# A change to a kernel

A Trainium2 kernel in Tile. Each change is traced through the code before it is run; then its result is given, and at the end why.

## The inputs

From the reference program:

~~~python
D_MODEL = 1024
BATCH = 1
SEQ = 4096
DEPTH = 1
DEC_BATCH = 1
DEC_SEQ = 1024
PAST_LEN = 128
N_MEM = 256
HEAD_DIM = 64
D_HY = 384
N_ATT_HEADS = 6
D_ATT = N_ATT_HEADS * HEAD_DIM
N_MEM_HEADS = 4
D_MEM = N_MEM_HEADS * HEAD_DIM
D_MIX = D_HY + D_ATT + D_MEM
D_IN = 3 * D_HY + 3 * D_ATT + D_MEM + D_MIX
FILTER_BANDS = 16
FILTER_EMB = 1 + 2 * FILTER_BANDS
FILTER_HIDDEN = 64
DECAY_TARGET = 1e-2
FAST_DECAY_PCT = 0.3
SLOW_DECAY_PCT = 1.5
DILATED_CONFIGS = ((128, 1), (512, 4), (2048, 16))
N_BUCKETS = 32
MAX_DISTANCE = 1024
RMS_EPS = 1e-6
NEG_INF = -1e30
kernel_name = 'hymba_hyena_dilated_memxattn_encoder'
_drawn_inputs = setup_inputs
def setup_inputs(seed: int = 0) -> dict:
    key = jax.random.key(seed)
    ks = jax.random.split(key, 24)
    f32 = jnp.float32
    nrm = lambda k, shape, s: jax.random.normal(k, shape, f32) * s
    gain = lambda k, shape: 1.0 + 0.02 * jax.random.normal(k, shape, f32)
    return {
        'x_prompt': jax.random.normal(ks[0], (BATCH, SEQ, D_MODEL), f32),
        'x_sample': jax.random.normal(ks[1], (DEC_BATCH, DEC_SEQ, D_MODEL), f32),
        'mem_prompt': jax.random.normal(ks[2], (BATCH, N_MEM, D_MODEL), f32),
        'mem_sample': jax.random.normal(ks[3], (DEC_BATCH, N_MEM, D_MODEL), f32),
        'norm_in': gain(ks[4], (DEPTH, D_MODEL)),
        'w_in': nrm(ks[5], (DEPTH, D_MODEL, D_IN), D_MODEL ** -0.5),
        'hy_conv_w': nrm(ks[6], (DEPTH, 3, 3 * D_HY), 3 ** -0.5),
        'hy_conv_b': nrm(ks[7], (DEPTH, 3 * D_HY), 0.02),
        'hy_filt_w1': nrm(ks[8], (DEPTH, FILTER_EMB, FILTER_HIDDEN), FILTER_EMB ** -0.5),
        'hy_filt_b1': nrm(ks[9], (DEPTH, FILTER_HIDDEN), 0.02),
        'hy_filt_freq': gain(ks[10], (DEPTH, FILTER_HIDDEN)),
        'hy_filt_w2': nrm(ks[11], (DEPTH, FILTER_HIDDEN, FILTER_HIDDEN), FILTER_HIDDEN ** -0.5),
        'hy_filt_b2': nrm(ks[12], (DEPTH, FILTER_HIDDEN), 0.02),
        'hy_filt_w3': nrm(ks[13], (DEPTH, FILTER_HIDDEN, 2 * D_HY), FILTER_HIDDEN ** -0.5),
        'hy_skip': nrm(ks[14], (DEPTH, D_HY), 1.0),
        'att_q_norm': gain(ks[15], (DEPTH, HEAD_DIM)),
        'att_k_norm': gain(ks[16], (DEPTH, HEAD_DIM)),
        'mem_norm': gain(ks[17], (DEPTH, D_MODEL)),
        'w_mem_kv': nrm(ks[18], (DEPTH, D_MODEL, 2 * D_MEM), D_MODEL ** -0.5),
        'mem_q_norm': gain(ks[19], (DEPTH, HEAD_DIM)),
        'mem_k_norm': gain(ks[20], (DEPTH, HEAD_DIM)),
        'w_out': nrm(ks[21], (DEPTH, D_MIX, D_MODEL), D_MIX ** -0.5),
        'rel_bias': nrm(ks[22], (N_BUCKETS, N_ATT_HEADS), 0.1),
    }
def setup_inputs(seed=0):
    import zlib
    import numpy as np
    out = dict(_drawn_inputs(seed))
    spreads = {}
    factors = {'norm_in': 3.165,
     'hy_conv_b': 3.739,
     'hy_filt_b1': 4.713,
     'hy_filt_freq': 6.913,
     'hy_filt_b2': 4.14,
     'att_q_norm': 49.01,
     'att_k_norm': 38.614,
     'mem_norm': 21.779,
     'mem_q_norm': 22.235,
     'mem_k_norm': 22.53,
     'rel_bias': 64.0}
    for name, (base, spread) in spreads.items():
        noise = np.random.default_rng([zlib.crc32(name.encode()), seed]).standard_normal(out[name].shape)
        drawn = base * np.exp(spread * noise) if base else spread * noise
        out[name] = __import__('jax').numpy.asarray(drawn.astype(out[name].dtype))
    for name, factor in factors.items():
        out[name] = (out[name] * factor).astype(out[name].dtype)
    return out
~~~

## The kernel

This version passes the check below. Parts that the changes do not touch are left out, as marked.

~~~python
import math
from contextlib import ExitStack
import numpy as np
import concourse.bass as bass
import concourse.tile as tile
from concourse import mybir
from concourse._compat import with_exitstack
from concourse.bass_isa import ReduceOp
from concourse.masks import make_identity
F32 = mybir.dt.float32
F32R = mybir.dt.float32r
F16 = mybir.dt.float16
I32 = mybir.dt.int32
AF = mybir.ActivationFunctionType
ALU = mybir.AluOpType
AX = mybir.AxisListType
PSUM = bass.MemoryType.PSUM
DRAM = bass.MemoryType.DRAM
P = 128
DM = 1024
KC = DM // P
DH = 384
H = 6
HM = 4
E = 64
NMEM = 256
EPS = 1e-6
NEG = -1e30
CONFIGS = ((128, 1), (512, 4), (2048, 16))
C_QH, C_QL, C_MQ, C_K = 0, 768, 1152, 1664
ROW = C_K + 768
E1 = E + 1
VH = H * E1
VW = VH + DH
YW = VH + H
N1 = 128
TWO_PI = 2.0 * math.pi
MAGIC = 12582912.0
def _split16(a):
    a = np.asarray(a, np.float64)
    hi = a.astype(np.float16)
    lo = (a - hi.astype(np.float64)).astype(np.float16)
    return hi, lo
def shape_constants(L):
    f32 = np.float32
    N = 2 * L
    NB = N // N1
# ... lines 48 to 59 left out
    def w_of(k1):
        ph = -TWO_PI * ((np.outer(n2, k2) / NB) % 1.0 + ((n2[:, None] * k1) % N) / N)
        return np.cos(ph), np.sin(ph)
    def real_of(k1):
        wr, wi = w_of(k1)
        m = np.block([[wr, wi], [-wi, wr]])
        mx = np.block([[-wi, wr], [-wr, -wi]])
        mi = np.block([[wr.T, -wi.T], [wi.T, wr.T]]) * 0.5
        md = np.block([[wr, wr], [-wi, -wi]]), np.block([[wi, wi], [wr, wr]])
        return m, mx, mi, md
    q = P // (2 * NB)
    G = -(-K1 // q)
    mats = np.zeros((G, P, 3, 2, P), np.float16)
    mdup = np.zeros((G, P, 2, 2, P), np.float16)
    for g in range(G):
        for l in range(q):
            k1 = q * g + l
            if k1 >= K1:
                continue
            s = slice(2 * NB * l, 2 * NB * (l + 1))
            m, mx, mi, md = real_of(k1)
            for j, a in enumerate((m, mx, mi)):
# ... lines 82 to 100 left out
def common_constants():
# ... lines 102 to 114 left out
    c["delta"] = np.ascontiguousarray(np.tile(np.abs(lin)[None, :], (P, 1)))
# ... lines 116 to 126 left out
    c["mask"] = np.tile(np.where(np.abs(rel) <= 64, 0.0, NEG).astype(np.float32)[None], (P, 1))
# ... lines 128 to 130 left out
def weave(tc, *streams):
    live = [[g, float(w), 0.0, p] for g, w, p in streams]
    while live:
        s = min(live, key=lambda v: v[2] / v[1])
        tc.cur_priority = s[3]
        try:
            s[2] += next(s[0])
        except StopIteration:
            live.remove(s)
        s[3] = tc.cur_priority
class Layer:
    def __init__(self, ctx, tc, x, out, seqs):
        self.tc, self.nc = tc, tc.nc
        self.x, self.out, self.seqs = x, out, seqs
        self.const = ctx.enter_context(tc.tile_pool(name="const", bufs=1))
        self.dram = ctx.enter_context(tc.tile_pool(name="dram", bufs=1, space=DRAM))
        self.hts, self.rows, self.vrows = {}, {}, {}
        self.yc, self.ym, self.gt = {}, {}, {}
        self.s_d, self.x0_d, self.as_d, self.bs, self.cv = {}, {}, {}, {}, {}
        self.kmT, self.vm, self.rn = {}, {}, {}
    def ld(self, out, in_):
        self.nc.sync.dma_start(out=out, in_=in_)
    def st(self, out, in_):
        self.nc.sync.dma_start(out=out, in_=in_)
    def rsqrt(self, pool, v, n, tag):
        nc = self.nc
        y = pool.tile([P, n], F32, tag=tag + "y", name="rs_y")
        t = pool.tile([P, n], F32, tag=tag + "t", name="rs_t")
        nc.vector.reciprocal(t, v)
        nc.scalar.activation(out=y, in_=t, func=AF.Sqrt)
        nc.vector.tensor_tensor(out=t, in0=y, in1=y, op=ALU.mult)
        nc.vector.scalar_tensor_tensor(out=t, in0=t, scalar=-0.5, in1=v, op0=ALU.mult, op1=ALU.mult)
        nc.vector.scalar_tensor_tensor(out=y, in0=t, scalar=1.5, in1=y, op0=ALU.add, op1=ALU.mult)
        return y
    def pow2(self, out, m):
        self.nc.vector.tensor_single_scalar(
            out=out.bitcast(I32), in_=m.bitcast(I32), scalar=0x7F800000, op=ALU.bitwise_and
        )
    def wsplit(self, pool, parts, S, gain=None, tag="ws", bufs=4):
        nc = self.nc
        n = len(parts)
        ws = []
        a = pool.tile([P, 4, 4], F32, tag=tag + "a", name="wsa", bufs=2)
        for j, (src, _, _) in enumerate(parts):
            w = pool.tile([P, KC, P], F32, tag=tag, name="ws", bufs=bufs)
# ... lines 176 to 195 left out
    def wparts(self, src, cols, dst):
        return [
            (src[:, c:c + P].rearrange("(k p) n -> p k n", p=P), dst[:, :, 0, d * P:(d + 1) * P],
             dst[:, :, 1, d * P:(d + 1) * P])
            for d, c in cols
        ]
    def mm3(self, out, lh, ll, rh, rl, n, pick_l, pick_r, cols=512):
        nc = self.nc
        for k in range(n):
            nc.tensor.matmul(out, pick_l(lh, k), pick_r(rh, k), start=(k == 0), stop=False)
            nc.tensor.matmul(out, pick_l(lh, k), pick_r(rl, k), start=False, stop=False)
            nc.tensor.matmul(out, pick_l(ll, k), pick_r(rh, k), start=False, stop=(k == n - 1))
            yield 3 * 0.425 * cols
    def setup(self):
        nc, c, x = self.nc, self.const, self.x
        self.ident = c.tile([P, P], F32, name="ident")
        make_identity(nc, self.ident)
        self.ident16 = c.tile([P, P], F16, name="ident16")
        nc.vector.tensor_copy(self.ident16, self.ident)
        self.ones = c.tile([P, P], F32, name="ones")
        nc.vector.memset(self.ones, 1.0)
        self.g_in = c.tile([P, KC], F32, name="g_in")
        self.ld(self.g_in, x["norm_in"][0].rearrange("(k p) -> p k", p=P))
        self.g_mem = c.tile([P, KC], F32, name="g_mem")
        self.ld(self.g_mem, x["mem_norm"][0].rearrange("(k p) -> p k", p=P))
        self.S_v = c.tile([P, H], F32, name="S_v")
        self.S_mem = c.tile([P, 4], F32, name="S_mem")
        gains = c.tile([P, 4, E], F32, name="gains")
        for i, nm in enumerate(("att_q_norm", "att_k_norm", "mem_q_norm", "mem_k_norm")):
            self.ld(gains[:, i], x[nm][0].partition_broadcast(P))
        self.gk = c.tile([P, 2, E], F32, name="gk")
        nc.vector.tensor_tensor(out=self.gk, in0=gains[:, 0:4:2], in1=gains[:, 1:4:2], op=ALU.mult)
        a = c.tile([P, 2, 4], F32, name="gsc")
# ... lines 229 to 237 left out
        self.lsc = c.tile([P, 2, 3], F32, name="lsc")
# ... lines 239 to 241 left out
        self.dft = c.tile([P, 4, P], F16, name="dft")
        self.ld(self.dft, x["dft"].rearrange("p (a b) -> p a b", a=4))
        self.cinv, self.mgroups = {}, {}
        for i, (off, L) in enumerate(self.seqs):
            self.cinv[i] = c.tile([P, 2, 64], F16, name=f"cinv{i}")
            self.ld(self.cinv[i], x[f"cinv{i}"].rearrange("p (a b) -> p a b", a=2))
            self.kmT[i] = c.tile([P, 2 * HM, NMEM], F16, name=f"kmT{i}")
            self.vm[i] = c.tile([P, 2, HM * E1 + HM * E], F16, name=f"vm{i}")
            self.rows[i] = self.dram.tile([L, ROW], F16, name=f"rows{i}")
            self.vrows[i] = self.dram.tile([L, VW], F16, name=f"vrows{i}")
            self.s_d[i] = self.dram.tile([3, P, L], F32, name=f"s_d{i}")
            self.x0_d[i] = self.dram.tile([3, P, L], F32, name=f"x0_d{i}")
            self.cv[i] = self.dram.tile([3, P, L], F32, name=f"cv{i}")
            NB = 2 * L // N1
            G = -(-65 // (P // (2 * NB)))
            self.as_d[i] = self.dram.tile([P, NB, 768], F16, name=f"as_d{i}")
            self.as_d[i, "k"] = self.dram.tile([P, NB, 768], F16, name=f"as_k{i}")
            self.bs[i] = self.dram.tile([P, G, 768], F16, name=f"bs{i}")
            self.yc[i] = [self.dram.tile([L, YW], F32, name=f"yc{i}_{j}") for j in range(3)]
            self.ym[i] = self.dram.tile([L, 256], F32, name=f"ym{i}")
            self.gt[i] = [self.dram.tile([P, KC, 512], F32, name=f"gt{i}_{b}") for b in range(L // 512)]
            for b in range(L // P):
                self.hts[i, b] = self.dram.tile([P, 16 * P], F16, name=f"hts{i}_{b}")
    def norm_rows(self, pool, src, bufs=2):
        nc = self.nc
        xt = pool.tile([P, DM], F32, tag="xt", name="xt", bufs=bufs + 1)
        self.ld(xt, src)
        sq = pool.tile([P, DM], F32, tag="sq", name="sq", bufs=1)
        v = pool.tile([P, 1], F32, tag="nv", name="nv", bufs=2)
# ... lines 271 to 273 left out
        xn = pool.tile([P, 2, DM], F16, tag="xn", name="xn", bufs=bufs)
# ... lines 275 to 279 left out
    def prep_tile(self, pool, i, b, hT):
        xn = self.norm_rows(pool, self.x[f"x{i}"][b * P:(b + 1) * P, :])
        self.nc.sync.dma_start_transpose(out=hT, in_=xn.rearrange("p a b -> p (a b)"))
        self.st(self.hts[i, b].rearrange("p (a b) -> p a b", a=16), hT)
    def qkv_weights(self, pool, wpool):
        nc = self.nc
        self.wA = wA = pool.tile([P, KC, 2, 1408], F16, name="wA", bufs=1)
# ... lines 287 to 291 left out
        S = pool.tile([P, 11], F32, name="S_w", bufs=1)
        self.S2 = pool.tile([P, 16], F32, name="S2", bufs=1)
        self.Sr = Sr = pool.tile([P, 16], F32, name="Sr", bufs=1)
# ... lines 295 to 300 left out
    def qkv(self, pool, ps):
# ... lines 302 to 305 left out
        for n, (i, b) in enumerate(tiles):
            h = pool.tile([P, 16, P], F16, tag="hA", name="hA", bufs=3)
            self.ld(h, self.hts[i, b].rearrange("p (a b) -> p a b", a=16))
            zs = pool.tile([P, 1024], F32, tag="zs", name="zs", bufs=2)
            for c0, w in groups:
                z = ps.tile([P, 512], F32, tag="d", name="z", bufs=3)
# ... lines 312 to 319 left out
            sq = pool.tile([P, 1024], F32, tag="sq", name="sq", bufs=1)
            nc.gpsimd.tensor_tensor(out=sq, in0=zs, in1=zs, op=ALU.mult)
            v = pool.tile([P, 16], F32, tag="hv", name="hv", bufs=2)
# ... lines 323 to 333 left out
            rw = pool.tile([P, ROW], F16, tag="rw", name="rw", bufs=2)
# ... lines 335 to 347 left out
            vr = pool.tile([P, VW], F16, tag="vr", name="vr", bufs=2)
# ... lines 349 to 356 left out
    def memory_kv(self, pool, ps):
        nc, x = self.nc, self.x
        wm = pool.tile([P, KC, 2, 512], F16, name="wm", bufs=1)
        S = self.S_mem
        self.wsplit(pool, self.wparts(x["w_mem_kv"][0], [(j, j * P) for j in range(4)], wm), S, self.g_mem)
        Sr = pool.tile([P, 2, 4], F32, name="Srm", bufs=1)
# ... lines 363 to 365 left out
        self.S_vm = self.const.tile([P, HM], F32, name="S_vm")
        for j in range(2):
            nc.vector.tensor_copy(self.S_vm[:, 2 * j:2 * j + 2], S[:, 2 + j:3 + j].to_broadcast([P, 2]))
        for i in range(len(self.seqs)):
            for b in range(2):
                xn = self.norm_rows(pool, x[f"mem{i}"][b * P:(b + 1) * P, :], 1)
                hT = pool.tile([P, 16, P], F16, tag="hT", name="hT", bufs=1)
                nc.sync.dma_start_transpose(out=hT, in_=xn.rearrange("p a b -> p (a b)"))
                z = ps.tile([P, 512], F32, tag="e", name="z", bufs=2)
                yield from self.mm3(z, 0, 1, 0, 1, KC, lambda a, k: hT[:, KC * a + k, :], lambda a, k: wm[:, k, a, :])
                sq = pool.tile([P, 1024], F32, tag="sq", name="sq", bufs=1)
                nc.scalar.activation(out=sq[:, 0:256], in_=z[:, :256], func=AF.Square)
                v = pool.tile([P, 4], F32, tag="mv", name="mv", bufs=2)
# ... lines 379 to 383 left out
                kn = pool.tile([P, 4, E], F32, tag="kn", name="kn", bufs=1)
# ... lines 385 to 391 left out
                rw = pool.tile([P, 2, HM, 2, E], F16, tag="mrw", name="mrw", bufs=1)
# ... lines 393 to 408 left out
    def bias_tables(self, pool, ps):
        nc, x, c = self.nc, self.x, self.const
        oh = pool.tile([32, 3, 3 * P], F32, name="oh", bufs=1)
        self.ld(oh, x["onehot"].rearrange("p (a b) -> p a b", a=3))
        rb = pool.tile([32, H], F32, name="rb", bufs=1)
        self.ld(rb, x["rel_bias"])
        rbb = pool.tile([32, H, P], F32, name="rbb", bufs=1)
        nc.vector.tensor_copy(rbb, rb.unsqueeze(2).to_broadcast([32, H, P]))
        mask = pool.tile([P, 3 * P], F32, name="mask", bufs=1)
        self.ld(mask, x["mask"])
        self.tab_d = self.dram.tile([18, P * 384], F32, name="tab_d")
        for cf in range(3):
            for h in range(H):
                e = ps.tile([P, 512], F32, tag="e", name="e", bufs=2)
                nc.tensor.matmul(e[:, :384], rbb[:, h, :], oh[:, cf, :], start=True, stop=True)
                t = pool.tile([P, 384], F32, tag="tb", name="tb", bufs=2)
# ... lines 425 to 429 left out
    def hyena_filter(self, pool, ps, psf):
        nc, x = self.nc, self.x
        small = pool.tile([P, 5], F32, name="fsm", bufs=1)
# ... lines 433 to 437 left out
        w1 = pool.tile([66, P], F32, name="fw1", bufs=1)
        w2 = pool.tile([P, P], F32, name="fw2", bufs=1)
# ... lines 440 to 444 left out
        w3 = pool.tile([P, DH], F32, name="fw3", bufs=1)
        for a in range(2):
            self.ld(w3[64 * a:64 * a + 64, :], x["hy_filt_w3"][0][:, a * DH:(a + 1) * DH])
        m = pool.tile([P, 6], F32, name="fm", bufs=1)
# ... lines 449 to 454 left out
        w3s = pool.tile([P, 2, DH], F16, name="fw3s", bufs=1)
# ... lines 456 to 461 left out
        delta = pool.tile([P, DH], F32, name="delta", bufs=1)
# ... lines 463 to 465 left out
    def filter_time(self, pool, psf, small, w1, w2, w3s, delta, m):
        nc, x = self.nc, self.x
        hid = pool.tile([P, max(L for _, L in self.seqs)], F32, name="hid", bufs=1)
        bd = [pool.tile([P, 2, 8, P], F16, name=f"bd{j}", bufs=1) for j in range(2)]
        for j in range(2):
            nc.gpsimd.memset(bd[j], 0.0)
        def sin_layer(dst, src_ps, frb):
            a = pool.tile([P, 512], F32, tag="fa", name="fa", bufs=1)
            r = pool.tile([P, 512], F32, tag="fr", name="fr", bufs=1)
# ... lines 475 to 487 left out
        for i, (off, L) in enumerate(self.seqs):
            NB = 2 * L // N1
            for t0 in range(0, L, 512):
                ft = pool.tile([66, 512], F32, tag="ft", name="ft", bufs=1)
                self.ld(ft, x[f"feats{i}"][:, t0:t0 + 512])
                p1 = psf.tile([P, 512], F32, tag="e", name="p1", bufs=2)
                nc.tensor.matmul(p1, w1, ft, start=True, stop=True)
                yield 860
                h1 = pool.tile([P, 512], F32, tag="h1", name="h1", bufs=1)
                sin_layer(h1, p1, small[:, 3:4])
                p2 = psf.tile([P, 512], F32, tag="e", name="p2", bufs=2)
# ... lines 499 to 501 left out
            tneg = pool.tile([P, 2], F32, tag="tneg", name="tneg", bufs=1)
            self.ld(tneg, x[f"tneg{i}"])
            dec = pool.tile([P, DH], F32, tag="dec", name="dec", bufs=1)
            nc.scalar.activation(out=dec, in_=delta, func=AF.Exp, scale=tneg[:, 0:1])
            step = pool.tile([P, DH], F32, tag="step", name="step", bufs=1)
            nc.scalar.activation(out=step, in_=delta, func=AF.Exp, scale=tneg[:, 1:2])
            ksum = pool.tile([P, DH], F32, tag="ksum", name="ksum", bufs=1)
            hv = hid[:, :L].rearrange("p (n t) -> p t n", t=NB)
            for n0 in range(0, NB, 8):
                b = bd[(n0 // 8) % 2]
                for a in range(2):
                    rs = slice(64 * a, 64 * a + 64)
                    nc.scalar.activation(out=b[rs, 0, :, rs], in_=hv[rs, n0:n0 + 8, :], func=AF.Copy)
                    nc.gpsimd.tensor_tensor(
# ... lines 516 to 524 left out
                for n4 in range(n0, n0 + 8, 4):
                    av = pool.tile([P, 4, 2, DH], F16, tag="fav", name="fav", bufs=2)
                    for n2 in range(n4, n4 + 4):
                        f = psf.tile([P, 512], F32, tag="e", name="f", bufs=2)
# ... lines 529 to 533 left out
                        kt = pool.tile([P, DH], F32, tag="kt", name="kt", bufs=2)
                        nc.vector.tensor_tensor(out=kt, in0=f[:, :DH], in1=dec, op=ALU.mult)
                        nc.gpsimd.tensor_tensor(out=dec, in0=dec, in1=step, op=ALU.mult)
                        ks = pool.tile([P, 2, DH], F16, tag="ks", name="ks", bufs=2)
# ... lines 538 to 544 left out
                        a1 = psf.tile([P, 512], F32, tag="f", name="a1", bufs=2)
# ... lines 546 to 554 left out
            kn = psf.tile([P, 512], F32, tag="e", name="kn", bufs=2)
            nc.tensor.matmul(kn[:, :DH], self.ones, ksum, start=True, stop=True)
            yield 650
            v = pool.tile([P, DH], F32, tag="kv", name="kv", bufs=1)
            nc.vector.tensor_scalar(out=v, in0=kn[:, :DH], scalar1=m[:, 4:5], scalar2=None, op0=ALU.add)
            self.rn[i] = self.const.tile([P, DH], F32, name=f"rn{i}")
            nc.vector.tensor_scalar_mul(self.rn[i], self.rsqrt(pool, v, DH, "kr"), 128.0 / 16.0)
    def groups_of(self, i):
        NB = 2 * self.seqs[i][1] // N1
        return NB, P // (2 * NB)
    def load_stage(self, pool, i, src, g0, n, tag, nb, bufs=2):
        nc = self.nc
        NB, q = self.groups_of(i)
        if q == 1:
            t = pool.tile([P, nb, 768], F16, tag=tag, name=tag, bufs=bufs)
# ... lines 570 to 573 left out
        t = pool.tile([P, 17, 768], F16, tag=tag + "s", name=tag + "s", bufs=1)
        nc.vector.memset(t[:, 16, :], 0.0)
        nc.vector.memset(t[0:32, 0, :], 0.0)
        for l in range(q):
            n = len(range(l, 65, q))
            self.ld(t[32 * l:32 * l + 16, 0:n], src[l:65:q].rearrange("k n c -> n k c"))
            k0 = 1 if l == 0 else 0
            self.ld(t[32 * l + 16:32 * l + 32, k0:16], src[64 + l + q * k0:128:q].rearrange("k n c -> n k c"))
        return t
    def batches(self, i, nb):
        NB, q = self.groups_of(i)
        if q > 1:
            return [(g, 1) for g in range(17)]
        return [(0, 1)] + [(g, min(nb, 64 - g)) for g in range(1, 64, nb)] + [(64, 1)]
    def hyena_weights(self, pool, wpool):
        nc, x = self.nc, self.x
        wh = pool.tile([P, KC, 2, 1152], F16, name="wh", bufs=1)
        cw = pool.tile([P, 9, 3], F32, name="cw", bufs=1)
        for j in range(3):
            self.ld(cw[:, :, j], x["hy_conv_w"][0][j].rearrange("(c p) -> p c", p=P))
        cb = pool.tile([P, 9], F32, name="cb", bufs=1)
        self.ld(cb, x["hy_conv_b"][0].rearrange("(c p) -> p c", p=P))
        for js in ((0, 3, 6), (1, 4, 7), (2, 5, 8)):
            sh = pool.tile([P, 3], F32, name=f"Sh{js[0]}", bufs=1)
# ... lines 598 to 601 left out
    def hyena_proj(self, pool, ps):
        nc = self.nc
        wh, cw, cb = self.hy
        tail = pool.tile([P, 9, 2], F32, name="tail", bufs=1)
        self.smax = {}
        blocks = [(i, b) for i, (off, L) in enumerate(self.seqs) for b in range(L // 512)]
        def load(n):
            i, b = blocks[n]
            hT = pool.tile([P, 4, 16, P], F16, tag="hB", name="hB", bufs=2)
            for t in range(4):
                self.prep_tile(pool, i, 4 * b + t, hT[:, t])
            return hT
        nxt = load(0)
        for n, (i, b) in enumerate(blocks):
            L = self.seqs[i][1]
            nb = L // 512
            if b == 0:
                self.smax[i] = self.const.tile([P, 3, nb], F32, name=f"smax{i}")
            hT = nxt
            if n + 1 < len(blocks):
                nxt = load(n + 1)
            first, last = b == 0, b == nb - 1
# ... lines 624 to 626 left out
            for c in range(3):
                us = []
                for g in range(3):
                    j = 3 * g + c
                    z = ps.tile([P, 512], F32, tag="d", name="zh", bufs=3)
# ... lines 632 to 636 left out
                    zb = pool.tile([P, 516], F32, tag="zb", name="zb", bufs=2)
# ... lines 638 to 646 left out
                    u = pool.tile([P, 514], F32, tag=f"u{g}", name="u", bufs=1)
# ... lines 648 to 682 left out
    def load_group(self, pool, g):
# ... lines 684 to 688 left out
        kT = pool.tile([P, 6, 384], F16, tag="kT", name="kT", bufs=2)
        qT = pool.tile([P, 9, 256], F16, tag="qT", name="qT", bufs=2)
        v = pool.tile([P, 3, VW], F16, tag="v", name="v", bufs=2)
        if g["pair"]:
            for a in range(2):
                nc.sync.dma_start_transpose(out=kT[:, :, 64 * a:64 * a + 64], in_=rows[r + a, :, C_K:ROW])
                nc.sync.dma_start_transpose(out=qT[:, :, 64 * a:64 * a + 64], in_=rows[r + a, :, C_QH:C_MQ])
                self.ld(v[64 * a:64 * a + 64, 0, :], vr[r + a])
            g["chunks"] = {0: 0}
        else:
            nc.sync.dma_start_transpose(out=kT[:, :, :nk], in_=rows[r, g["k0"]:g["k1"], C_K:ROW])
            nc.sync.dma_start_transpose(
                out=qT[:, :, :g["nq"]], in_=rows[r, g["q0"]:g["q0"] + g["nq"], C_QH:C_MQ]
            )
            cuts = [g["k0"]] + list(range(g["q0"] + 64, g["k1"], 128))
            ends = cuts[1:] + [g["k1"]]
            g["chunks"] = {s: j for j, s in enumerate(cuts)}
            full = [j for j, (s, e) in enumerate(zip(cuts, ends)) if e - s == 128]
            part = [j for j, (s, e) in enumerate(zip(cuts, ends)) if e - s != 128]
            if full:
                f0, nf = full[0], len(full)
                assert full == list(range(f0, f0 + nf))
                self.ld(
                    v[:, f0:f0 + nf, :],
                    vr[r, cuts[f0]:cuts[f0] + 128 * nf].rearrange("(j p) c -> p j c", p=P),
                )
            for j in part:
                self.ld(v[:ends[j] - cuts[j], j, :], vr[r, cuts[j]:ends[j]])
        g["kT"], g["qT"], g["v"] = kT, qT, v
    def attention(self, pool, ps):
        nc = self.nc
# ... lines 720 to 724 left out
        def scores(n):
            gi, t = tiles[n]
            g = groups[gi]
            if t == 0 and gi + 1 < len(groups):
                self.load_group(pool, groups[gi + 1])
            q0 = g["q0"] + t * P
            if g["pair"]:
                ks, ke, tb, t0 = 0, 128, self.tabp, 0
                chunks = [(0, 128, 0)]
            else:
                ks, ke = max(0, q0 - 64), min(g["n"], q0 + 192)
                tb, t0 = tab[g["cf"]], ks - (q0 - 64)
                chunks = [(ks - ks, q0 + 64 - ks, g["chunks"][ks]), (q0 + 64 - ks, ke - ks, g["chunks"][q0 + 64])]
            W = ke - ks
            kc = ks - g["k0"]
            pt = pool.tile([P, H, 256], F32, tag="pt", name="pt", bufs=4)
            y = pool.tile([P, YW], F32, tag="y", name="y", bufs=4)
            mx = pool.tile([P, H], F32, tag="mx", name="mx", bufs=4)
            for pr in range(3):
                s = ps.tile([P, 2, 256], F32, tag="e", name="s", bufs=2)
                for a in range(2):
                    h = 2 * pr + a
                    nc.tensor.matmul(
                        s[:, a, :W], g["qT"][:, h, t * P:(t + 1) * P], g["kT"][:, h, kc:kc + W],
                        start=True, stop=False,
                    )
                    lr = slice(64 * a, 64 * a + 64)
                    nc.tensor.matmul(
                        s[:, a, :W], g["qT"][lr, 6 + pr, t * P:(t + 1) * P], g["kT"][lr, h, kc:kc + W],
                        start=False, stop=True,
                    )
                    nc.vector.tensor_tensor_reduce(
                        out=pt[:, h, :W], in0=s[:, a, :W], in1=tb[:, h, t0:t0 + W], scale=self.lsc[:, 0, 0:1],
                        scalar=-3.0e38, op0=ALU.add, op1=ALU.max, accum_out=mx[:, h:h + 1],
                    )
                yield 4 * 110
            nc.vector.tensor_scalar_mul(y[:, VH:YW], mx, -1.0)
            for h in range(H):
                nc.scalar.activation(
                    out=pt[:, h, :W], in_=pt[:, h, :W], func=AF.Exp, bias=y[:, VH + h:VH + h + 1],
                )
            state[n] = (g, q0, chunks, pt, y, W)
        def finish(n):
            g, q0, chunks, pt, y, W = state.pop(n)
            yp = ps.tile([P, 512], F32, tag="g", name="yp", bufs=1)
            res = []
            def tp(pr):
                tt = ps.tile([P, 2, 2, P], F32, tag="f", name="tt", bufs=2)
                for ci, (a0, a1, vj) in enumerate(chunks):
                    for a in range(2):
                        nc.tensor.transpose(tt[:a1 - a0, a, ci, :], pt[:, 2 * pr + a, a0:a1], self.ident)
                th = pool.tile([P, 2, 2, P], F16, tag="th", name="th", bufs=3)
                tl = pool.tile([P, 2, 2, P], F16, tag="tl", name="tl", bufs=3)
                if len(chunks) == 2 and all(a1 - a0 == P for a0, a1, _ in chunks):
                    nc.scalar.activation(out=th, in_=tt, func=AF.Copy)
                    nc.vector.tensor_tensor(out=tl, in0=tt, in1=th, op=ALU.subtract)
                else:
                    for ci, (a0, a1, vj) in enumerate(chunks):
                        k = a1 - a0
                        nc.scalar.activation(out=th[:k, :, ci, :], in_=tt[:k, :, ci, :], func=AF.Copy)
                        nc.vector.tensor_tensor(
                            out=tl[:k, :, ci, :], in0=tt[:k, :, ci, :], in1=th[:k, :, ci, :], op=ALU.subtract
                        )
                return th, tl
            def pv(pr, th, tl):
                for a in range(2):
                    h = 2 * pr + a
                    last = len(chunks) - 1
                    for ci, (a0, a1, vj) in enumerate(chunks):
                        k = a1 - a0
                        o = yp[:, h * E1:(h + 1) * E1]
                        vh = g["v"][:k, vj, h * E1:(h + 1) * E1]
                        vl = g["v"][:k, vj, VH + h * E:VH + (h + 1) * E]
                        nc.tensor.matmul(o, th[:k, a, ci, :], vh, start=(ci == 0), stop=False)
                        nc.tensor.matmul(o[:, :E], th[:k, a, ci, :], vl, start=False, stop=False)
                        nc.tensor.matmul(o, tl[:k, a, ci, :], vh, start=False, stop=(ci == last))
            for pr in range(3):
                res.append(tp(pr))
                yield 430
                if pr:
                    pv(pr - 1, *res[pr - 1])
                    yield 320
            yield 0
            pv(2, *res[2])
            yield 320
            nc.scalar.activation(out=y[:, :VH], in_=yp[:, :VH], func=AF.Copy)
            dst = self.yc[g["seq"]][g["cf"]].rearrange("(n d) c -> d n c", d=g["dil"])
            if g["pair"]:
                for a in range(2):
                    self.st(dst[g["r"] + a], y[64 * a:64 * a + 64])
            else:
                self.st(dst[g["r"], q0:q0 + P], y)
        LAG = 2
        fin = {}
        for n in range(len(tiles) + LAG + 1):
            s = scores(n) if n < len(tiles) else iter(())
            m = n - LAG
            if 0 <= m < len(tiles):
                fin[m] = finish(m)
            f = fin.get(m, iter(()))
            o = fin.pop(m - 1, iter(()))
            for part in ((s, 1), (f, 1), (o, 2), (s, 1), (f, 2), (s, 2), (f, 3)):
                for _ in range(part[1]):
                    try:
                        yield next(part[0])
                    except StopIteration:
                        break
    def mem_attention(self, pool, ps):
        nc = self.nc
        for i, (off, L) in enumerate(self.seqs):
            km, vm = self.kmT[i], self.vm[i]
            for b in range(L // 256):
                qT = pool.tile([P, 9, 256], F16, tag="qT", name="qT", bufs=2)
                nc.sync.dma_start_transpose(out=qT[:, 0:4], in_=self.rows[i][b * 256:(b + 1) * 256, C_MQ:C_K])
                for t in range(2):
                    pt = pool.tile([P, H, 256], F32, tag="pt", name="pt", bufs=4)
                    y = pool.tile([P, YW], F32, tag="y", name="y", bufs=4)
                    mx = pool.tile([P, H], F32, tag="mx", name="mx", bufs=4)
                    sm = pool.tile([P, H], F32, tag="sm", name="sm", bufs=3)
                    for pr in range(2):
                        s = ps.tile([P, 2, 256], F32, tag="e", name="s", bufs=2)
                        for a in range(2):
                            h = 2 * pr + a
                            for half in range(2):
                                nc.tensor.matmul(
                                    s[:, a, :], qT[:, h, t * P:(t + 1) * P], km[:, 4 * half + h, :],
                                    start=(half == 0), stop=(half == 1),
                                )
                        nc.vector.tensor_reduce(out=mx[:, 2 * pr:2 * pr + 2], in_=s, axis=AX.X, op=ALU.max)
                        nc.vector.tensor_scalar_mul(
                            mx[:, 2 * pr:2 * pr + 2], mx[:, 2 * pr:2 * pr + 2], self.lsc[:, 1, 2:3]
                        )
                        for a in range(2):
                            h = 2 * pr + a
                            nc.scalar.activation(
                                out=pt[:, h, :], in_=s[:, a, :], func=AF.Exp, bias=mx[:, h:h + 1],
# ... lines 861 to 863 left out
                    yp = ps.tile([P, 512], F32, tag="g", name="yp", bufs=1)
                    for pr in range(2):
                        tt = ps.tile([P, 2, 2, P], F32, tag="f", name="tt", bufs=2)
                        for a in range(2):
                            for ci in range(2):
                                nc.tensor.transpose(
                                    tt[:, a, ci, :], pt[:, 2 * pr + a, ci * P:(ci + 1) * P], self.ident
                                )
                        th = pool.tile([P, 2, 2, P], F16, tag="th", name="th", bufs=3)
                        tl = pool.tile([P, 2, 2, P], F16, tag="tl", name="tl", bufs=3)
# ... lines 874 to 876 left out
                        for a in range(2):
                            h = 2 * pr + a
                            o = yp[:, h * E1:(h + 1) * E1]
                            for ci in range(2):
# ... lines 881 to 896 left out
    def gate_weights(self, pool, wpool):
        nc, x = self.nc, self.x
        wg = pool.tile([P, KC, 2, 1024], F16, name="wg", bufs=1)
        Sg = pool.tile([P, 8], F32, name="Sg", bufs=1)
        for j0 in (0, 4):
            self.wsplit(
                wpool, self.wparts(x["w_in"][0], [(j, 2560 + j * P) for j in range(j0, j0 + 4)], wg),
                Sg[:, j0:j0 + 4], self.g_in,
            )
        self.gw = wg, Sg
    def gates(self, pool, ps):
# ... lines 908 to 910 left out
        def load(n):
            i, b = blocks[n]
            hT = pool.tile([P, 4, 16, P], F16, tag="hB", name="hB", bufs=2)
            for t in range(4):
                self.ld(hT[:, t], self.hts[i, 4 * b + t].rearrange("p (a b) -> p a b", a=16))
            return hT
        nxt = load(0)
        for n, (i, b) in enumerate(blocks):
            hT = nxt
            if n + 1 < len(blocks):
                nxt = load(n + 1)
            for j in range(8):
                z = ps.tile([P, 512], F32, tag="d", name="zg", bufs=3)
# ... lines 924 to 928 left out
                o = pool.tile([P, 512], F32, tag="go", name="go", bufs=3)
                nc.scalar.activation(out=o, in_=z, func=AF.Identity, scale=Sg[:, j:j + 1])
                self.st(self.gt[i][b][:, j, :], o)
    def long_conv(self, pool, ps, i):
        nc, x = self.nc, self.x
        L = self.seqs[i][1]
        NB, q = self.groups_of(i)
        nb = L // 512
        m = pool.tile([P, 3, 4], F32, tag="lm", name="lm", bufs=1)
# ... lines 938 to 943 left out
        with self.pool("pc1") as sub:
            s16 = sub.tile([P, 3, 2 * L], F16, name="s16", bufs=1)
            for t0 in range(0, L, 1024):
                for c in range(3):
                    sv = s16[:, c].rearrange("p (a l) -> p a l", a=2)
                    t = sub.tile([P, 1024], F32, tag="sl", name="sl", bufs=2)
# ... lines 950 to 959 left out
        with self.pool("pc3") as sub:
            big = sub.tile([P, 3, L], F32, name="big", bufs=1)
            yield from self.conv_stage3(sub, ps, i, big, m)
    def conv_stage1(self, pool, ps, i, s16):
        nc = self.nc
        L = self.seqs[i][1]
        NB, q = self.groups_of(i)
        views = [s16[:, c, :2 * L].rearrange("p (n t) -> p t n", t=NB) for c in range(3)]
        for n0 in range(0, NB, 4):
            av = pool.tile([P, 4, 2, DH], F16, tag="av", name="av", bufs=2)
            for n2 in range(n0, n0 + 4):
                tp = ps.tile([P, 1024], F16, tag="g", name="tp", bufs=1)
# ... lines 972 to 974 left out
                ts = pool.tile([P, DH], F16, tag="ts", name="ts", bufs=3)
                nc.vector.tensor_copy(ts, tp[:, :DH])
                a1 = ps.tile([P, 512], F32, tag="e", name="a1", bufs=2)
# ... lines 978 to 985 left out
    def conv_stage2(self, pool, ps, i):
        nc, x = self.nc, self.x
        NB, q = self.groups_of(i)
        PASSES = ((0, 0), (0, 1), (1, 0))
        if q > 1:
            AK = self.load_stage(pool, i, self.as_d[i, "k"], 0, 17, "fk2", 17)
            A = self.load_stage(pool, i, self.as_d[i], 0, 17, "fa2", 17)
        for g0, n in self.batches(i, 4):
            ag = g0
            if q == 1:
                AK = self.load_stage(pool, i, self.as_d[i, "k"], g0, n, "fk2", 4)
                A = self.load_stage(pool, i, self.as_d[i], g0, n, "fa2", 4)
                ag = 0
            kr = slice(0, 64) if (q == 1 and g0 in (0, 64)) else slice(0, P)
            mt = pool.tile([P, 4, 3, 2, P], F16, tag="mt", name="mt", bufs=2)
            self.ld(mt[:, :n], x[f"mats{i}"][g0:g0 + n].rearrange("g p (m a b) -> p g m a b", m=3, a=2))
            if q > 1:
                md = pool.tile([P, 4, P], F16, tag="md", name="md", bufs=2)
                self.ld(md, x[f"mdup{i}"][g0].rearrange("p (a b) -> p a b", a=4))
            bo = pool.tile([P, 4, 2, DH], F16, tag="bo", name="bo", bufs=2)
            for j in range(n):
                kt = pool.tile([P, 2, DH], F32, tag="kt", name="kt", bufs=2)
                for v in range(1 if q == 1 else 2):
                    kp = ps.tile([P, 512], F32, tag="e", name="kp", bufs=2)
# ... lines 1010 to 1024 left out
                for v in range(2):
                    xp = ps.tile([P, 512], F32, tag="f", name="xp", bufs=2)
# ... lines 1027 to 1032 left out
                    p = pool.tile([P, DH], F32, tag=f"p{v}", name="p", bufs=2)
# ... lines 1034 to 1037 left out
                yy = pool.tile([P, 2, DH], F16, tag="yy", name="yy", bufs=2)
                nc.scalar.activation(out=yy[:, 0], in_=t[0], func=AF.Copy)
                nc.gpsimd.tensor_tensor(out=yy[:, 1], in0=t[0], in1=yy[:, 0], op=ALU.subtract)
                bp = ps.tile([P, 512], F32, tag="e", name="bp", bufs=2)
# ... lines 1042 to 1049 left out
    def conv_stage3(self, pool, ps, i, out, m):
        nc = self.nc
        L = self.seqs[i][1]
# ... lines 1053 to 1055 left out
        for n0 in range(0, NB, nbat):
            bt = pool.tile([P, nbat, 768], F16, tag="bt", name="bt", bufs=2)
# ... lines 1058 to 1069 left out
            for c in range(3):
                o = ps.tile([P, nbat, 64], F32, tag="f", name="o", bufs=2)
# ... lines 1072 to 1083 left out
    def out_weights(self, pool, wpool):
        nc, x = self.nc, self.x
        self.wo = wo = pool.tile([P, KC, 2, DM], F32R, name="wo", bufs=1)
        for k in range(KC):
            w = wpool.tile([P, DM], F32, tag="wos", name="wos", bufs=2)
            self.ld(w, x["w_out"][0][k * P:(k + 1) * P, :])
            nc.scalar.activation(out=wo[:, k, 0], in_=w, func=AF.Copy)
            nc.vector.tensor_tensor(out=wo[:, k, 1], in0=w, in1=wo[:, k, 0].bitcast(F32), op=ALU.subtract)
    def output(self, pool, ps):
        nc, x, wo = self.nc, self.x, self.wo
        skip = pool.tile([P, 3], F32, name="skip", bufs=1)
        self.ld(skip, x["hy_skip"][0].rearrange("(c p) -> p c", p=P))
        B = 256
        blocks = [(i, b) for i, (off, L) in enumerate(self.seqs) for b in range(L // B)]
        def hy(n):
            i, b = blocks[n]
            sl = slice(b * B, (b + 1) * B)
            ld3 = []
            for nm, d in (("hc", self.cv[i]), ("hs", self.s_d[i]), ("hx", self.x0_d[i])):
                t = pool.tile([P, 3, B], F32, tag=nm, name=nm, bufs=2)
                self.ld(t, d[:, :, sl].rearrange("c p l -> p c l"))
                ld3.append(t)
            g = pool.tile([P, KC, B], F32, tag="gg", name="gg", bufs=2)
# ... lines 1107 to 1115 left out
            mx = pool.tile([P, 3, B], F32, tag="mxh", name="mxh", bufs=2)
            nc.gpsimd.tensor_tensor(out=mx, in0=cvt, in1=g[:, 0:3], op=ALU.mult)
            return g, mx
        def merge(n, t):
            i, b = blocks[n]
            t0 = b * B + t * P
            y3 = pool.tile([P, 3, YW], F32, tag="y3", name="y3", bufs=2)
            for j in range(3):
                self.ld(y3[:, j], self.yc[i][j][t0:t0 + P])
            ya = pool.tile([P, 640], F32, tag="ya", name="ya", bufs=2)
            self.ld(ya[:, DH:640], self.ym[i][t0:t0 + P])
            xr = pool.tile([P, DM], F32, tag="xr", name="xr", bufs=2)
            self.ld(xr, x[f"x{i}"][t0:t0 + P, :])
            w = pool.tile([P, 3, H], F32, tag="mw", name="mw", bufs=2)
            d = pool.tile([P, 3, H], F32, tag="md", name="md", bufs=2)
# ... lines 1131 to 1158 left out
            return ya, xr
        todo = [(n, t) for n in range(len(blocks)) for t in range(B // P)]
        pend = {0: hy(0)}
        ms = {0: merge(0, 0), 1: merge(0, 1)}
        def mixed(k):
            n, t = todo[k]
            g, mxh = pend[n]
            ya, xr = ms.pop(k)
            ts = slice(t * P, (t + 1) * P)
            hi = pool.tile([P, KC, P], F32R, tag="mhi", name="mhi", bufs=2)
            lo = pool.tile([P, KC, P], F32R, tag="mlo", name="mlo", bufs=2)
            mm = pool.tile([P, 5, P], F32, tag="mm", name="mm", bufs=2)
            for c0, nchunk in ((0, 4), (4, 1)):
                tp = ps.tile([P, 4, P], F32, tag="f", name="ot", bufs=2)
# ... lines 1173 to 1183 left out
        for k, (n, t) in enumerate(todo):
            i, b = blocks[n]
            if t == 0 and n + 1 < len(blocks):
                pend[n + 1] = hy(n + 1)
            if k + 2 < len(todo):
                ms[k + 2] = merge(*todo[k + 2])
            hi, lo, xr = cur
            if k + 1 < len(todo):
                cur = mixed(k + 1)
            if t == B // P - 1:
                pend.pop(n)
            for hf in range(2):
                o = ps.tile([P, 512], F32, tag="d", name="oo", bufs=3)
# ... lines 1197 to 1205 left out
    def load_tables(self, pool):
        nc = self.nc
        self.tab = []
        for cf in range(3):
            t = pool.tile([P, H, 256], F32, name=f"tab{cf}", bufs=1)
# ... lines 1211 to 1216 left out
        bm = pool.tile([P, P], F32, name="bm", bufs=1)
        self.ld(bm, self.x["bmask"])
        self.tabp = pool.tile([P, H, P], F32, name="tabp", bufs=1)
# ... lines 1220 to 1222 left out
    def pool(self, name, space=None, side=None):
        kw = {"space": space} if space is not None else {}
        return self.tc.tile_pool(name=name, bufs=1, side=side, reuse_waits="tile", **kw)
    def run(self):
# ... lines 1227 to 1229 left out
        with self.pool("ps", PSUM) as ps:
# ... lines 1231 to 1233 left out
                def side():
                    with self.pool("p1f", side="right") as sub:
                        yield from self.hyena_filter(sub, ps, ps)
                    with self.pool("p1b", side="right") as sub:
                        yield from self.bias_tables(sub, ps)
                    with self.pool("p1m", side="right") as sub:
                        yield from self.memory_kv(sub, ps)
                weave(tc, (self.hyena_proj(pool, ps), 466, 2 * step), (side(), 170, step))
            tc.cur_priority = 3 * step
            with self.pool("p2", side="right") as pool:
                with self.pool("p2w", side="right") as wpool:
                    self.qkv_weights(pool, wpool)
                def fft():
                    for i in range(len(self.seqs)):
                        with self.pool("pc0") as sub:
                            yield from self.long_conv(sub, ps, i)
# ... lines 1250 to 1257 left out
                    def att():
                        yield from self.attention(pool, ps)
                        yield from self.mem_attention(pool, ps)
# ... lines 1261 to 1270 left out
def tile_layer(ctx: ExitStack, tc: tile.TileContext, x, out, seqs):
    Layer(ctx, tc, x, out, seqs).run()
_SEQS = ((0, 4096), (4096, 1024))
_PARAMS = [
# ... lines 1275 to 1278 left out
def device_inputs(inputs, seqs, xs, mems):
    arrays = {n: np.ascontiguousarray(inputs[n]) for n in _PARAMS}
    arrays.update(common_constants())
    for i, (off, L) in enumerate(seqs):
        arrays[f"x{i}"] = np.ascontiguousarray(np.asarray(inputs[xs[i]]).reshape(L, DM))
        arrays[f"mem{i}"] = np.ascontiguousarray(np.asarray(inputs[mems[i]]).reshape(NMEM, DM))
        for k, v in shape_constants(L).items():
            arrays[f"{k}{i}"] = v
    return {k: np.ascontiguousarray(v) for k, v in arrays.items()}
def kernel(**inputs):
# ... lines 1289 to 1294 left out
    for name, a in arrays.items():
        feed[f"in_{name}"] = a
        aps[name] = nc.dram_tensor(f"in_{name}", a.shape, mybir.dt.from_np(a.dtype), kind="ExternalInput").ap()
    outs = [nc.dram_tensor(f"out_{i}", (L, DM), F32, kind="ExternalOutput").ap() for i, (_, L) in enumerate(seqs)]
# ... lines 1299 to 1305 left out
~~~

## The check

Each version is built for the chip and then run in the instruction-level simulator with its race detector on. The run must end, and the outputs must be finite and agree with the reference within bounds. A version can fail by a data race, a semaphore race, a deadlock, NaN or inf, wrong values, a read of memory that it has not written, or a refusal by the build. The simulator fills memory that was never written with NaN and refuses most reads of bytes that still belong to an earlier tile. Tile gives a tile its slot at its first write; tiles of one tag take their slots in the order in which the code first writes them, while other ready work may be reordered; a deadlock over slots is found when the kernel is built. The race detector takes semaphore waits and drains, with what follows from them, as order. Queue order serves between TensorE's matmuls and transposes, except in the row-tile case below; on another engine it does not order a compute instruction's write after an earlier compute instruction's read, whatever the distance. It also counts as data races, when nothing orders them, two engines on one PSUM bank and 32-partition quadrant, reads included; two matmuls from different row tiles of one tiling mode into one bank and quadrant; and two Pool instructions in which different Q7 cores both read or both write the same 16 partitions, the cores being counted from each operand's start partition. A wait on an engine's compute instruction covers its earlier compute instructions. Most reads of SBUF or PSUM bytes last written under another tensor's name are refused, padding included.

## Change 1, to the kernel above

~~~diff
--- before.py
+++ after.py
@@ -740,24 +740,24 @@
             pt = pool.tile([P, H, 256], F32, tag="pt", name="pt", bufs=4)
             y = pool.tile([P, YW], F32, tag="y", name="y", bufs=4)
             mx = pool.tile([P, H], F32, tag="mx", name="mx", bufs=4)
-            for pr in range(3):
+            for heads in ((0, 2), (1, 3), (4,), (5,)):
                 s = ps.tile([P, 2, 256], F32, tag="e", name="s", bufs=2)
-                for a in range(2):
-                    h = 2 * pr + a
+                for a, h in enumerate(heads):
                     nc.tensor.matmul(
                         s[:, a, :W], g["qT"][:, h, t * P:(t + 1) * P], g["kT"][:, h, kc:kc + W],
                         start=True, stop=False,
                     )
-                    lr = slice(64 * a, 64 * a + 64)
+                    lr = slice(64 * (h % 2), 64 * (h % 2) + 64)
                     nc.tensor.matmul(
-                        s[:, a, :W], g["qT"][lr, 6 + pr, t * P:(t + 1) * P], g["kT"][lr, h, kc:kc + W],
+                        s[:, a, :W], g["qT"][lr, 6 + h // 2, t * P:(t + 1) * P], g["kT"][lr, h, kc:kc + W],
                         start=False, stop=True,
                     )
+                for a, h in enumerate(heads):
                     nc.vector.tensor_tensor_reduce(
                         out=pt[:, h, :W], in0=s[:, a, :W], in1=tb[:, h, t0:t0 + W], scale=self.lsc[:, 0, 0:1],
                         scalar=-3.0e38, op0=ALU.add, op1=ALU.max, accum_out=mx[:, h:h + 1],
                     )
-                yield 4 * 110
+                yield 215 * len(heads)
             nc.vector.tensor_scalar_mul(y[:, VH:YW], mx, -1.0)
             for h in range(H):
                 nc.scalar.activation(
@@ -823,7 +823,7 @@
                 fin[m] = finish(m)
             f = fin.get(m, iter(()))
             o = fin.pop(m - 1, iter(()))
-            for part in ((s, 1), (f, 1), (o, 2), (s, 1), (f, 2), (s, 2), (f, 3)):
+            for part in ((s, 1), (f, 1), (o, 2), (s, 1), (f, 2), (s, 1), (f, 2), (s, 2)):
                 for _ in range(part[1]):
                     try:
                         yield next(part[0])
~~~

### Trace

**Step 1: the diff, hunk by hunk.**
- Hunk 1a: `for pr in range(3)` becomes `for heads in ((0, 2), (1, 3), (4,), (5,))`. There are now four `s` tiles per attention tile, tag "e", `bufs=2`, each [P, 2, 256] F32 (2 KiB per partition, one bank).
- Hunk 1b: `lr` and the qT index are rewritten from `a`, `pr` to `h % 2`, `6 + h // 2`.
- Hunk 1c: `tensor_tensor_reduce` moves into a second loop, after the matmuls of both heads.
- Hunk 1d: the yield becomes `215 * len(heads)`, so `scores` yields four times instead of three.
- Hunk 2: the list of parts that drives `s`, `f`, `o` changes its counts.

**Step 2: indices.** For h = 0..5 the old code used `lr = 64*a` with a = h % 2, and `6 + pr` with pr = h // 2. The new expressions give the same values: h=3 gives rows 64:128 and column 7, and h=5 gives rows 64:128 and column 8. Heads 0, 2, 1, 3, 4, 5 cover all six exactly once, so every `pt[:, h, :W]` and `mx[:, h:h + 1]` is still written before `tensor_scalar_mul(y[:, VH:YW], mx, -1.0)`. For heads 4 and 5 only half 0 of `s` is written, and only half 0 is read. Closed.

**Step 3: do different row tiles now meet in one bank without a wait?** The moved reductions drop the VectorE read that stood between the two heads' matmuls. With heads (0, 1) that would have put K=64 matmuls of rows 0:64 and 64:128 in the same bank. The new pairs are (0, 2), both rows 0:64, and (1, 3), both rows 64:128. Within one `s` tile the half-height matmuls therefore share a row tile, and the others are full-height K=128, a different tiling mode. Reuse of a slot, (0, 2) to (4,) and (1, 3) to (5,) while nothing else takes tag "e" between them, comes after the release of the earlier tile. That release depends on its reductions, which depend on its matmuls. No conflict arises here.

**Step 4: does the second head's `start=True` damage the first head's sum?** Head 0 in half 0 runs start=True, then start=False, stop=True. Only then does head 2 clear the bank's bits. The Trainium skill's page "PSUM — Partial Sum Buffer" states that such a start clears bits and leaves data it does not write in place. Half 0 takes no further accumulation, so its finished sum survives until the reduction. Sizes are 256 × 4 = 1 KiB per half, within the bank. VectorE takes one PSUM tensor, `s`, and one table from SBUF. Legal and correct.

**Step 5: is `scores` still run to its end?** It has four yields, then a tail with the negation, the Exps and `state[n] = (...)`. That needs five `next` calls. The new list gives s 1 + 1 + 1 + 2 = 5. The fifth runs the tail and raises StopIteration, so `state` is filled for each n and `state.pop(n)` two trips later finds its key. This half is balanced.

**Step 6: is `finish` still run to its end?** Its yields are counted from the code:
- pr=0: `tp(0)`, yield 1.
- pr=1: `tp(1)`, yield 2; `pv(0)`, yield 3.
- pr=2: `tp(2)`, yield 4; `pv(1)`, yield 5.
- `yield 0`, yield 6.
- `pv(2, *res[2])`, `yield 320`, yield 7.
- Tail: `nc.scalar.activation(out=y[:, :VH], in_=yp[:, :VH], func=AF.Copy)`, then `self.st(...)`, reached only by an eighth `next`.

Old list: f gets 1 + 2 + 3 = 6 in its own trip. As `o` in the following trip it gets 2, for 8 in total, so the tail runs. New list: f gets 1 + 2 + 2 = 5, and `o` gets 2, for 7 in total.

**Step 7: run by hand.**
- n=2, m=0: `fin[0]` is created; f is advanced to yield 1, then 3, then 5.
- n=3, m=1: `fin.pop(0)` gives `o`. Its two calls reach yield 6 and yield 7 (after `pv(2)`). The name `o` is rebound on the next trip, and the generator has left `fin`, so it is never advanced again.
- Middle trip m=k: the same five calls, then two at n = k + 3.
- Last: `range(len(tiles) + LAG + 1)` ends at n = len + 2, m = len. There `f` is `iter(())`, and `o = fin.pop(len - 1)` again receives two calls and stops at yield 7.

Can another line finish the generators? `fin` is local, `o` occurs only once in the list, and the printed text after the loop goes straight to `mem_attention`. Dropping a generator does not run the code after its yield. So the Copy out of `yp` and both `self.st(dst...)` forms are emitted for no tile at all.

**Step 8: who else writes `yc`?** `self.yc[i]` is made in `setup` as `self.dram.tile([L, YW], F32, ...)`. The only printed writer is the tail of `finish`. `merge` reads it: `self.ld(y3[:, j], self.yc[i][j][t0:t0 + P])`, for j = 0..2 and every output block. The left-out lines of `attention` precede `scores`, and those of `merge` follow the loads; neither is guessed at. On the printed lines, all three DRAM tiles of both sequences are read without a write.

**Step 9: remaining places.** Could the unread `yp` (tag "g", `bufs=1`) block its slot? Its accessors are the `pv` matmuls, all emitted through `pv(2)`. The next tile's `pv(0)` comes in the first `(f, 2)`, after `(o, 2)`, so releases still follow code order and no deadlock appears. `y` has columns VH:YW written and read as Exp bias, so its slot is also released. No other printed consumer depends on the missing tail.

**Step 10: weighing.** The regrouping into equal-parity heads holds, and `scores` is driven correctly. The certain fault is the missing eighth step of `finish`: attention results stay in `yp`, and `merge` loads `yc` that nothing has written, on every schedule. The forecast is a read of never-written memory. NaN in the output would only follow from that same read, and a refusal while building over the unwritten tile is a lesser possibility.

Verdict before the run: it reads memory that it has not written, or goes out of bounds (chance of passing: 3 in 100).

### Result

The version produced NaN or inf.

~~~text
NonfiniteError: yc0_0_108 has 50688 nan elements, 100%
~~~

## Trying a fix

Steps 6 to 8 found this. `yc0_0_108` begins with the name of `yc[0][0]`, and 50688 = 128 × 396, that is P × `YW`: one `y3[:, j]` load. The repair owes `finish` its eighth call, and a last `(f, 3)` restores the old split.

~~~diff
--- before.py
+++ after.py
@@ -824,5 +824,5 @@
             f = fin.get(m, iter(()))
             o = fin.pop(m - 1, iter(()))
-            for part in ((s, 1), (f, 1), (o, 2), (s, 1), (f, 2), (s, 1), (f, 2), (s, 2)):
+            for part in ((s, 1), (f, 1), (o, 2), (s, 1), (f, 2), (s, 1), (f, 3), (s, 2)):
                 for _ in range(part[1]):
                     try:
~~~

`finish` gets 1 + 2 + 3 = 6 calls in its own trip and 2 as `o`, so the Copy and the stores are emitted before the next tile's `pv(0)` takes the one `yp` slot. `scores` keeps its five calls. The head grouping, masked until now, is the remaining risk: half-height and full-height matmuls follow each other in one bank. The original already mixed those heights within each head's sum, so a pass is likely. Chance of passing: 91 in 100.

The patched version passed the check.

The run confirms that eight calls reach the tail of `finish` and that the regrouped heads, masked before, pass with it; the patched version was not run on a chip. The patch cures the fault: the Copy and the stores are emitted again. Apart from that one count it keeps every part of the change. A third call in `(o, 2)` would also reach the tail. No run tested the head grouping or the new yield values alone.

## Why change 1 failed

A generator's code after its last yield runs only on one `next` more than it has yields. That follows from the code's own counts; that the lost stores then show as NaN follows from the check, which fills unwritten memory with it. Before the change, the counts 1 + 2 + 3 and 2 for `o` protected these lines. By the code a chip would be harmed too, since `merge` would consume DRAM bytes that this kernel never stored; not run.

The trace in hindsight. The cause was right: steps 6 and 7 decided it, and step 8 tied the loss to the `merge` load.

Step 10 forecast a read of never-written memory and put NaN second ("would only follow from that same read"). The check reported that read as NaN in `yc`, the source of the load, and not in an output.

The first result settles two doubts: the build did not refuse the unwritten tile, and no deadlock over `yp` (step 9) came first. Step 8 left open what the left-out lines of `attention` and `merge` do; the 100% NaN agrees that none of them had written this slice.

The patched version keeps the regrouped heads of steps 2 to 4, and its pass agrees with those steps, as it does with the five calls that step 5 counts for `scores`.

To carry over. When a change edits a list that drives generators by counted `next` calls, count each generator's yields and require at least one more call than that, over all trips, if code follows the last yield. Here, rebalancing the calls for `s` silently took one from `f`.
